# A change to a kernel

A Trainium2 kernel in raw Bass. Each change is traced through the code before it is run; then its result is given, and at the end why.

## The inputs

From the reference program:

~~~python
D_MODEL = 1024
BATCH = 1
SEQ = 256
DEPTH = 2
CTX_LEN = 256
GRID_W = 64
N_EVEN = (DEPTH + 1) // 2
N_ODD = DEPTH // 2
A_GROUPS = 4
A_GROUP_DIM = 128
A_WIDTH = A_GROUPS * A_GROUP_DIM
A_CHUNK = 128
B_HEADS = 4
B_HEAD_DIM = 128
B_WIDTH = B_HEADS * B_HEAD_DIM
B_CONV = 3
GDN_CHUNK = 64
AB_SPLITS = (A_WIDTH, 2 * A_WIDTH, 2 * A_WIDTH + 3 * B_WIDTH, 2 * A_WIDTH + 4 * B_WIDTH,
             2 * A_WIDTH + 4 * B_WIDTH + 2 * B_HEADS)
AB_IN = 2 * A_WIDTH + 4 * B_WIDTH + 4 * B_HEADS
AB_MIX = A_WIDTH + B_WIDTH
C_HEADS = 8
C_NOPE = 128
C_ROPE = 64
C_VDIM = 128
C_Q_LORA = 384
C_KV_LORA = 256
C_IN = C_Q_LORA + C_KV_LORA + C_ROPE
Q_BLOCK = 128
ROPE_THETA = 10000.0
D_FF = 2816
FFN_CONV = 3
EPS = 1e-6
DEPTH_2 = 1
HEAD_DIM = 64
MIX_WIDTH = D_MODEL
N_HEADS_A = (MIX_WIDTH // 2) // HEAD_DIM
N_HEADS_B = (MIX_WIDTH // 2) // HEAD_DIM
D_NOPE = HEAD_DIM
D_ROPE = HEAD_DIM // 2
KV_RANK = 2 * HEAD_DIM
V_DIM = HEAD_DIM
IDX_HEADS = 8
IDX_DIM = HEAD_DIM
TOPK_MAX = 256
def setup_inputs(seed=0):
    out = dict(first_inputs(seed))
    for name, value in second_inputs(seed + 1).items():
        if name != "x":
            out[name + "_2"] = value
    return out
def setup_inputs(seed=0):
    import zlib
    import numpy as np
    out = dict(_drawn_inputs(seed))
    spreads = {}
    factors = {'a_ln_g': 5.429,
     'a_ln_b': 7.828,
     'b_norm_g': 3.759,
     'mla_q_norm_g': 8.0,
     'mla_kv_norm_g': 4.925,
     'kv_norm_g_2': 8.0,
     'norm_cross_g_2': 8.0,
     'norm_mem_g_2': 8.0,
     'norm_mlp_g_2': 9.67,
     'norm_final_g_2': 7.434}
    for name, (base, spread) in spreads.items():
        noise = np.random.default_rng([zlib.crc32(name.encode()), seed]).standard_normal(out[name].shape)
        drawn = base * np.exp(spread * noise) if base else spread * noise
        out[name] = __import__('jax').numpy.asarray(drawn.astype(out[name].dtype))
    for name, factor in factors.items():
        out[name] = (out[name] * factor).astype(out[name].dtype)
    return out
~~~

## The kernel

This version passes the check below. Parts that the changes do not touch are left out, as marked.

~~~python
import math
from contextlib import ExitStack
import concourse.bass as bass
from concourse import mybir
P = 128
D = 1024
KC = D // P
SEQ = 256
T2 = 2 * SEQ
D_FF = 2816
FC = D_FF // P
D_FF_2 = 4096
# ... lines 13 to 219 left out
def two_blocks_kernel(nc, x_in, mem_in, a_head, a_stream, cond_rows, w_stream, cols, gdn_tables, late_tables, ident, ws_t, bs_row, ln_rows, w_uk, w_uv, out):
# ... lines 221 to 224 left out
    with ctx:
# ... lines 226 to 314 left out
        S = place("state", [P, 2, HEADS, P])
# ... lines 316 to 355 left out
        SA = place("pair_small", [P, 4, 3, 2])
        WUK = place("w_uk_sb", [P, 4, P])
        WUV = place("w_uv_sb", [P, 8, 64])
        KCR = place("cross_k", [P, 8, SEQ])
        VC = place("cross_v", [P, 2, 1024])
        KM = place("rope_key_rows", [P, 4, SEQ])
        cursor[0] = late
        QC = place("cross_q", [P, 8, SEQ])
        cursor[0] = late
        AH2 = place("act_high2", [P, 32, SEQ], F32R)
        AL2 = place("act_low2", [P, 32, SEQ], F32R)
        late_end = end - 2 * BLOCK * 4
        cursor[0] = a_ring_at
        WH2 = place("w_high2", [P, 2, BLOCK], F32R)
        cursor[0] = late_end
        WL2 = place("w_low2", [P, 2, BLOCK], F32R)
        cursor[0] = tmp_at
        PB = place("probs", [P, 3, T2])
        PT = place("probs_t", [P, 2, 4, P])
        SX = place("scores", [P, 2, 2, SEQ])
        RT = place("rot", [P, 2, SEQ])
        def slot(n):
            late_block = n - B0["in1"]
            return n % 2 if late_block < 0 else (B0["in1"] % 2, 1 - B0["in1"] % 2, 2, 3)[late_block % 4]
        def slot_before(n):
            late_block = n - B0["in1"]
            return n - 2 if late_block < 2 else B0["in1"] - 1 if late_block < 4 else n - 4
        def lead(name):
            return 2 if B0[name] < B0["in1"] else 3
        def wh(n):
            return WH[:, slot(n), :] if slot(n) < 2 else WH2[:, slot(n) - 2, :]
        def wl(n):
            return WL[:, slot(n), :] if slot(n) < 2 else WL2[:, slot(n) - 2, :]
        PL = [ctx.enter_context(nc.psum_tensor(f"proj{i}", [P, 512], F32)) for i in range(2)]
        BK = [ctx.enter_context(nc.psum_tensor(f"bank{i}", [P, 512], F32)) for i in range(6)]
        MROWS = [BK[1], BK[5]]
        ROWS = [(BK[0], BK[1]), (PL[0], PL[1])]
        SUMS = [BK[i] for i in (0, 2, 3, 4)]
        OUT_BANKS = (PL, BK[0:2])
        def bank(i, a, b):
            return BK[i][:, 0:a * b].rearrange("p (a b) -> p a b", a=a)
        def col(name, j=0):
            return C[:, COL_AT[name] + j:COL_AT[name] + j + 1]
        def gtab(name, j=0, w=P):
            return GTAB[:, GDN_AT[name] + j * w:GDN_AT[name] + (j + 1) * w]
        def ltab(name, j=0, w=SEQ):
            return LTAB[:, LATE_AT[name] + j * w:LATE_AT[name] + (j + 1) * w]
        def sem(name):
            return ctx.enter_context(nc.semaphore(name))
        cols_in, x_ready, gdn_in, ws_in, late_in, uk_in, mem_ready, out_done = map(
            sem, ("cols_in", "x_ready", "gdn_in", "ws_in", "late_in", "uk_in", "mem_ready", "out_done"))
        dn_scaled = sem("dn_scaled")
        a_first = [sem(f"a_first{i}") for i in range(4)]
        a_rows = [sem(f"a_rows{i}") for i in range(4)]
        m_front = sem("m_front")
        w_landed = [sem(f"w_landed{i}") for i in range(4)]
        a_landed = [sem(f"a_landed{i}") for i in range(2)]
        w_high, w_low, pe_done, tile_out, a_used = map(sem, ("w_high_ready", "w_low_ready", "pe_done", "tile_out", "a_used"))
        cond_ready, mod_ready, init, m_sum, m_rows, m_acc = map(
            sem, ("cond_ready", "mod_ready", "init", "m_sum", "m_rows", "m_acc"))
        rows_in = [sem(f"rows_in{i}") for i in range(2)]
        n_sq, n_early, n_ss, n_root, n_std, n_bc, n_xn, n_hi, n_lo = map(sem, ("n_sq", "n_early", "n_ss", "n_root", "n_std", "n_bc", "n_xn", "n_hi", "n_lo"))
        conv_mid, conv_done, silu_done, act_done, act_hi, act_lo = map(sem, ("conv_mid", "conv_done", "silu_done", "act_done", "act_hi", "act_lo"))
        dve_step, act_step = sem("dve_step"), sem("act_step")
        names = ("l2_sq l2_ss l2_log g_fac g_rows g_in g_soft g_tr g_tok g_cs g_cum g_exp gb_r gb_d gb_e gb_at gb_ax gb_q gb_k "
                 "gv_t gv_vb gv_k u_zero lv_ct lv_m lv_m1 lv_x lv_u lv_tu lv_tc uw_ready u_out w_out on_sq on_ss on_root on_std on_bc on_n on_y on_hi y_b "
                 "vt_t vt_out ln_mean ln_sq ln_std ln_r ln_n ln_g ln_v sp_s sp_b sp_y sp_hi y_a").split()
# ... lines 423 to 429 stand in the diff
            def __init__(self, name, heads, key_tiles, per_group, a0, e0, scale):
                self.name, self.heads, self.kt, self.per, self.a0, self.e0 = name, heads, key_tiles, per_group, a0, e0
                self.n, self.scale = 2 * heads, scale
                self.banks = [BK[0], BK[1], PL[0]] if name == "cross" else [BK[0], BK[1], PL[0], PL[1]]
                self.lag = per_group + 3
                self.steps = self.n - per_group + self.lag + 1
        class PairLayer:
            def __init__(self, name, a0, e0, scale):
                self.name, self.a0, self.e0, self.scale = name, a0, e0, scale
                self.n, self.per, self.lag = 8, 4, 9 if name == "dsa" else 7
                self.steps = self.n - self.per + self.lag + 1
                self.pairs = [(0, 4), (1, 5), (2, 6), (3, 7)] if name == "dsa" else [(0, 2), (1, 3), (4, 6), (5, 7)]
        MLA = Layer("mla", 8, 4, 4, 0, 0, 192 ** -0.5)
        DIL = PairLayer("dil", 16, 4, 64 ** -0.5)
        DSA = PairLayer("dsa", 24, 6, 96 ** -0.5)
        CRS = Layer("cross", 4, 2, 2, 32, 8, 256 ** -0.5)
        LAT = slice(SEQ, T2)
        CTX = slice(0, SEQ)
        ROPE1 = [(MQ[:, 8 + i, :], T0["uq"] + 8 + i, "m") for i in range(4)] + [(KR[:, LAT], T0["in1"] + 5, "m")]
        QI, KI, WI, LAT_KV, QR, KRP, QB, KB, QN = 0, 4, 5, 6, 7, 9, 10, 14, 18
        ROPE2_TILES = [*range(QI, QI + 4), KI, QR, QR + 1, KRP, *range(QB, QB + 4), *range(KB, KB + 4)]
        ROPE2 = [(PJ[:, i, :], T0["in2"] + i, "32" if i in (QR, QR + 1, KRP) else "64") for i in ROPE2_TILES]
        SIDE = 16
        TOP_AT, DIL_AT = range(4, 12), 4
        def rope_bank(r0, i):
            return BK[(4 if r0 else 2) + i % 2]
        def rope_at(m):
            return [i for i, tile_ in enumerate(ROPE2_TILES) if tile_ == m - 2]
        def index_at(b):
            return (2 * b, 2 * b + 1) if b < 8 else ()
        def index_bank(c):
            return BK[1 + 2 * (c % 2)]
        def latent_bank(h):
            return BK[2 - 2 * (h % 2)]
        def chunk_tile(k, d):
            return k if d == 0 else 1 - k
        def needs_w(st, q):
            return st > 0 or q not in (0, 3)
        def w_count(st, q):
            return 2 + q + 1 if st else (0, 1, 2, 2)[q]
        def q_decayed(st, q):
            tl, d = q // 2, q % 2
            at = st * SEQ + tl * P
            return QG0[:, tl, :, :] if d == 0 else QKV[:, 0:HEADS, at:at + P]
        GATES, UV_AT, GATE_AT = 12, 13, 21
        ROWS_AT = {18: 0, 20: 1, 22: 2, 23: 3}
        def rows_banks(st, q):
            return ROWS[0] if st == 0 else ROWS[q % 2]
        def squared(j):
            return (SQQ if j < 4 else SQK)[:, j % 4, :]
        def squares(name, k):
            width = NORMS[NORM_I[name]][2]
            if name == "n1_1":
                return SQN[:, k, :]
            if name == "mix":
                return TMP[:, k, CTX]
            return TMP[:, k, :] if width == T2 else TMP[:, k, LAT]
        def sq_count(name, k):
            if name in ("mix", "final1"):
                return NORM_C0["mix"] + 2 * k + (1 if name == "mix" else 2)
            return NORM_C0[name] + k + 1
        HALVES = (slice(0, 64), slice(64, P))
        def first_half(q):
            return HALVES[q % 2]
        def last_half(q):
            return HALVES[1 - q % 2]
        TURNS = [(3, 8), (16, 20)]
# ... lines 497 to 501 left out
        def _(pe):
# ... lines 503 to 546 left out
            def norm_spread(name):
                pe.wait_ge(n_std, NORM_I[name] + 1)
                for t in range(NORMS[NORM_I[name]][2] // P):
                    last = mm(BK[0][:, t * P:(t + 1) * P], STD[:, 8 + t:9 + t].to_broadcast([P, P]), ID[:], start=True, stop=True)
# ... lines 551 to 581 left out
            def rows(st, q):
# ... lines 583 to 591 left out
                for h in range(HEADS):
                    mm(sums[:, h * P:(h + 1) * P], RP[:, tt, d, h:h + 1].to_broadcast([P, P]), ID[:], start=True, stop=True)
                    last = mm(betas[:, h * P:(h + 1) * P], BR[:, tt, d, h:h + 1].to_broadcast([P, P]), ID[:], start=True, stop=True)
# ... lines 595 to 672 left out
            def out_spread(st):
                pe.wait_ge(G["on_std"], st + 1)
                for h in range(HEADS):
                    for t in range(2):
                        last = mm(OUT_BANKS[st][h // 2][:, h % 2 * SEQ + t * P:h % 2 * SEQ + (t + 1) * P], SM[:, 64 + 2 * h + t:65 + 2 * h + t].to_broadcast([P, P]), ID[:], start=True, stop=True)
# ... lines 678 to 919 left out
            def rotate(tiles, r0, some):
                for i in some:
                    x, t, which = tiles[i]
                    pe.wait_ge(tile_out, t + 3)
                    if i >= 2:
                        pe.wait_ge(A["rp_d"], r0 + i - 1)
                    mm(rope_bank(r0, i)[:, 0:SEQ], ltab("perm32" if which == "32" else "perm64", 0, P), x, start=True, stop=True).then_inc(A["rp_m"], 1)
# ... lines 927 to 931 left out
            pe.wait_ge(A["rp_d"], len(ROPE1))
            pe.wait_ge(tile_out, T0["out1"] + 2)
            def attend(ly, scores, values):
                nb = len(ly.banks)
                for a in range(ly.n + 3):
                    if a < ly.n:
                        if ly is MLA and a % 2 == 0:
                            if a >= nb:
                                pe.wait_ge(A["at_p"], a - nb + 2)
                            scores(a, ly.banks[a % nb:a % nb + 2])
                        elif ly is not MLA:
                            pe.wait_ge(A["at_p"], ly.a0 + max(0, a - nb + 1))
                            scores(a // 2, a % 2, ly.banks[a % nb]).then_inc(A["at_s"], 1)
                    if 2 <= a < ly.n + 2:
                        p = a - 2
                        pe.wait_ge(A["at_n"], ly.a0 + p + 1)
                        for k in range(ly.kt):
                            last = nc.tensor.transpose(BK[2 + p % 2][:, k * P:(k + 1) * P], PB[:, p % 3, k * P:(k + 1) * P], ID[:])
                        last.then_inc(A["at_t"], 1)
                    if a >= 3:
                        p = a - 3
                        pe.wait_ge(A["at_pt"], ly.a0 + p + 1)
                        e = p // ly.per
                        if p % ly.per == 0 and ly.e0 + e >= 2:
                            pe.wait_ge(A["at_y"], ly.e0 + e - 1)
                        h, qt = (p // 4 * 2 + p % 2, p // 2 % 2) if ly is MLA else (p // 2, p % 2)
                        values(h, qt, PT[:, p % 2, :, :]).then_inc(A["at_o"], 1)
            def pair_step(ly, a, scores, values):
                if a < ly.n:
                    pe.wait_ge(A["at_m"], ly.a0 + max(0, a - 1))
                    for i in range(2):
                        last = scores(ly.pairs[a // 2][i], a % 2, BK[a % 2][:, i * SEQ:i * SEQ + (1 + a % 2) * P])
                    last.then_inc(A["at_s"], 1)
                if 2 <= a < ly.n + 2:
                    p = a - 2
                    nk = 1 + p % 2
                    pe.wait_ge(A["at_n"], ly.a0 + p + 1)
                    for i in range(2):
                        for k in range(nk):
                            at = i * SEQ + k * P
                            last = nc.tensor.transpose(BK[2 + p % 2][:, (i * nk + k) * P:(i * nk + k + 1) * P], PB[:, p % 3, at:at + P], ID[:])
                    last.then_inc(A["at_t"], 1)
                if 3 <= a < ly.n + 3:
                    p = a - 3
                    e, nk = p // 2, 1 + p % 2
                    pe.wait_ge(A["at_pt"], ly.a0 + p + 1)
                    if ly is DSA:
                        if p == 0:
                            pe.wait_ge(A["at_y"], DSA.e0)
                        if p % 2 == 0 and e >= 2:
                            pe.wait_ge(A["ol_out"], e - 1)
                    elif p == 0:
                        pe.wait_ge(A["at_y"], DIL.e0)
                    for i in range(2):
                        last = values(ly.pairs[e][i], p % 2, PT[:, p % 2, i * nk:(i + 1) * nk, :], nk)
                    last.then_inc(A["at_o"], 1)
            def mla_scores(a, banks):
# ... lines 989 to 992 left out
                for i, o in enumerate(banks):
                    mm(o[:], MQ[HALVES[i], 8 + h // 2, q], KR[HALVES[i], :], start=False, stop=True).then_inc(A["at_s"], 1)
# ... lines 995 to 1000 left out
            project("out1", LAT, SEQ, lambda k: (A["at_y"], k // 2 + 1))
# ... lines 1002 to 1007 left out
            for c, x in ((10, CTX), (8, LAT)):
                for t in range(2):
                    o = BK[0][:, x.start + t * P:x.start + (t + 1) * P]
                    last = mm(o, STD[:, c + t:c + t + 1].to_broadcast([P, P]), ID[:], start=True, stop=True)
# ... lines 1012 to 1021 left out
            def index_logits(b):
                for c in index_at(b):
                    qt, h = c // 8, c % 8
                    po, w = 64 * (h % 2), (1 + c // 8) * P
                    if c >= 2:
                        pe.wait_ge(A["ix_r"], c - 1)
                    mm(index_bank(c)[:, 0:w], PJ[po:po + 64, QI + h // 2, qt * P:(qt + 1) * P], PJ[po:po + 64, KI, 0:w], start=True, stop=True).then_inc(A["ix_l"], 1)
# ... lines 1029 to 1032 left out
            pe.wait_ge(A["rp_d"], r1 + len(ROPE2))
            for qt in range(2):
                last = nc.tensor.transpose(BK[4][:, 8 * qt:8 * qt + 8], PJ[0:8, WI, qt * P:(qt + 1) * P], ID[0:8, 0:8])
            last.then_inc(A["we_t"], 1)
            norm_sum("kv2")
            for b in range(4):
# ... lines 1039 to 1041 left out
                if b == 2:
# ... lines 1043 to 1045 left out
                    last.then_inc(A["ct_t"], 1)
                index_logits(b)
            for j in range(SIDE):
# ... lines 1049 to 1063 left out
                if j == DIL_AT:
                    pe.wait_ge(A["ix_r"], 16)
                    pe.wait_ge(A["ql_out"], 8)
                    pe.wait_ge(A["ct_out"], 1)
                    pe.wait_ge(A["we_ready"], 1)
                    pe.wait_ge(tile_out, T0["xk"] + 2)
                if j >= DIL_AT:
                    pair_step(DIL, j - DIL_AT, dil_scores, dil_values)
            pe.wait_ge(tile_out, T0["out2"] + 2)
            pe.wait_ge(A["km_done"], 4)
# ... lines 1074 to 1082 left out
            def dsa_out(pair):
                pe.wait_ge(A["ol_out"], pair + 1)
                po = 64 * (pair % 2)
                for i in range(2):
                    last = mm(PL[pair // 2][po:po + 64, i * SEQ:(i + 1) * SEQ], WUV[:, DSA.pairs[pair][i], :], OL[:, pair % 2, i, :], start=True, stop=True)
                last.then_inc(A["ol_o"], 1)
            for a in range(DSA.n + 3):
                pair_step(DSA, a, dsa_scores, dsa_values)
# ... lines 1091 to 1093 left out
            def out2_products(part):
                n, t = B0["out2"], T0["out2"]
                for i, (j, k) in enumerate(out2_order[part]):
                    if i == 0:
                        weights(n + j)
                        free_bank(t + j)
                        pe.wait_ge(A["at_y"], DSA.e0 + 1 + part)
# ... lines 1101 to 1126 left out
            project("xo", LAT, SEQ, lambda k: (A["at_y"], CRS.e0 + k // 2 + 1))
# ... lines 1128 to 1214 left out
        def _(pool):
# ... lines 1216 to 1235 left out
                tok = slice(st * SEQ + tl * P, st * SEQ + (tl + 1) * P)
                pool.wait_ge(G["gb_e"], 2 * z + 2)
                if q % 2:
                    pool.wait_ge(G["gb_q"], z)
                    pool.wait_ge(G["gb_k"], 2 * st + tl + 1)
                nc.gpsimd.tensor_tensor(q_decayed(st, q), QKV[:, 0:HEADS, tok], ER[:, z % 2, :, :], ALU.mult).then_inc(G["gb_q"], 1)
            for q in range(4):
                decayed(0, q)
            for st in range(2):
                if st:
                    decayed(1, 0)
                    decayed(1, 1)
                for k, (lev, q) in enumerate(LEVELS):
                    b = k % 2
                    if lev == 0:
                        pool.wait_ge(G["gb_at"], 4 * st + q + 1)
                    if lev < NLEV - 1:
                        pool.wait_ge(G["lv_m"], NSTEP * st + max(0, k - 1))
                        if 2 <= k < 6:
                            pool.wait_ge(G["lv_u"], 4 * st + k - 1)
                        mask = gtab("lev", (NLEV - 1) * (q % 2) + lev, 64).unsqueeze(1).to_broadcast([P, HEADS, 64])
                        nc.gpsimd.tensor_tensor(CT[:, b, :, :], AT[:, q, :, :], mask, ALU.mult).then_inc(G["lv_ct"], 1)
                    if st and k in (4, 6):
                        decayed(1, k // 2)
                    if st == 0 and k == 8:
                        pool.wait_ge(m_acc, 2 + 2 * MOD_IN)
                        nc.gpsimd.memset(TU[:, 0:2, :, :], 0.0)
                        pool.wait_ge(G["gb_q"], 4)
                        pool.dma_start(LNR[:], ln_rows.rearrange("p (a b c) -> p a b c", a=2, b=4)).then_inc(ws_in, 16)
                    if st == 0 and k == 12:
                        nc.gpsimd.memset(TU[:, 2:4, :, :], 0.0).then_inc(G["u_zero"], 1)
                    if st == 0 and k == 9:
                        pool.dma_start(WS[:], ws_t).then_inc(ws_in, 16)
                    if st == 0 and k == 10:
                        pool.dma_start(BS[:], bs_row).then_inc(ws_in, 16)
                    if st and k in (8, 10, 12, 14):
                        t = k // 2 - 4
                        x = slice(t * P, (t + 1) * P)
                        pool.wait_ge(G["sp_b"], t + 1)
                        nc.gpsimd.tensor_tensor(UV[:, 0:4, x], UV[:, 0:4, x], UV[:, 4:8, x], ALU.mult).then_inc(G["sp_y"], 1)
                    if st == 0 and 24 <= k < 28:
                        t = k - 24
                        x = UV[:, 4:8, t * P:(t + 1) * P]
                        pool.wait_ge(ws_in, 48)
                        pool.wait_ge(G["ln_g"], t + 1)
                        nc.gpsimd.tensor_tensor(x, x, LNR[:, 1, :, :], ALU.add).then_inc(G["ln_v"], 1)
            for d in range(2):
                pool.wait_ge(sc_s[d], 3)
            for t in range(4):
                tok = slice(t * P, (t + 1) * P)
                pool.wait_ge(G["sp_hi"], t + 1)
                nc.gpsimd.tensor_tensor(HL[:, 0:4, tok], UV[:, 0:4, tok], HH[:, 0:4, tok], ALU.subtract).then_inc(G["y_a"], 1)
            sum_early("n2_0")
            pool.wait_ge(n_lo, NORM_S0["n2_0"] + KC)
            pool.dma_start(CB1[:], cond_rows).then_inc(rows_in[1], 16)
            sum_early("n1_1")
            pool.wait_ge(tile_out, T0["dn0"] + KC + 2)
            pool.dma_start(LTAB[:], late_tables).then_inc(late_in, 16)
            pool.wait_ge(n_xn, NORM_X0["n1_1"] + 8)
            pool.dma_start(X[:, :, CTX], mem_in).then_inc(mem_ready, 16)
            sum_early("n2_1")
            sum_early("mix", "final1")
            pool.wait_ge(tile_out, T0["dn1"] + KC + 2)
            pool.dma_start(WUK[:], w_uk).then_inc(uk_in, 16)
            pool.dma_start(WUV[:], w_uv).then_inc(uk_in, 16)
            nc.gpsimd.memset(KM[:], 0.0).then_inc(A["km_zero"], 1)
            pool.wait_ge(A["km_zero"], 1)
            pool.wait_ge(A["rp_d"], len(ROPE1) + ROPE2_TILES.index(KRP) + 1)
# ... lines 1304 to 1309 stand in the diff
        PJF = PJ[:].rearrange("p a b -> p (a b)")
        QCF = QC[:].rearrange("p a b -> p (a b)")
        QKVF = QKV[:].rearrange("p a b -> p (a b)")
        XF = X[:].rearrange("p a b -> p (a b)")
        MODF = MOD[:].rearrange("p a b c d -> p (a b c d)")
        NORM_OUT = {"cq": (CQH, CQL), "ckv": (CKH, CKL)}
        def norm_src(name, k):
            if name == "cq":
                return CQ[:, k, :]
            if name == "ckv":
                return CKV[:, k, :]
            if name == "kv2":
                return PJ[:, LAT_KV, :]
            if name == "mem":
                return X[:, k, CTX]
            return X[:, k, :] if NORMS[NORM_I[name]][2] == T2 else X[:, k, LAT]
        def norm_dst(name, k, low):
            if name in NORM_OUT:
                return NORM_OUT[name][low][:, k, :]
            x = CTX if name in ("mem", *UNSCALED) else LAT if NORMS[NORM_I[name]][2] == SEQ else slice(0, T2)
            return (HL if low else HH)[:, k, x]
        def streams(name):
            return [(CTX, 0), (LAT, 1)] if NORMS[NORM_I[name]][2] == T2 else [(CTX, 1)]
        @block.scalar
        def _(act):
            f = nc.scalar.activation
            steps = [0]
            def link(ins):
                steps[0] += 1
                ins.then_inc(act_step, 1)
                act.wait_ge(act_step, steps[0])
            def split(n, off=0):
                if n >= NBLK:
                    return
                act.wait_ge(w_landed[n % 4], 16 * (n // 4 + 1) + 4 * off)
                if n >= 2:
                    act.wait_ge(pe_done, DONE_BLOCK[slot_before(n)] + off)
                f(wh(n), RAW[:, n % 4, :], ACT.Copy).then_inc(w_high, 1)
            def done(t, off=0):
                act.wait_ge(pe_done, DONE_TILE[t] + off)
            def norm_start(name):
                i = NORM_I[name]
                f(SM[:, 32 + i:33 + i], col("one"), ACT.Sqrt)
                if NORM_S0[name]:
                    act.wait_ge(n_lo, NORM_S0[name])
                if i:
                    act.wait_ge(n_xn, NORM_X0[name])
            def square(name, k, ready):
                act.wait_ge(*ready)
                f(squares(name, k), norm_src(name, k), ACT.Square).then_inc(n_sq, 1)
            def norm_root(name):
                i = NORM_I[name]
                width = NORMS[i][2]
                features = {"cq": 384, "ckv": 256, "kv2": 128}.get(name, D)
                act.wait_ge(n_ss, i + 1)
                for t in range(width // P):
                    last = f(STD[:, t:t + 1], SUMS[t][:, 0:1], ACT.Sqrt, scale=1.0 / features, bias=col("eps"))
                last.then_inc(n_root, 1)
            def norm_high(name, some=None):
                _, nch, width = NORMS[NORM_I[name]]
                if name not in SPLIT:
                    return
                for k in some or range(nch):
                    act.wait_ge(n_xn, NORM_X0[name] + k + 1)
                    if name in MODULATED:
                        layer, part = MODULATED[name]
                        act.wait_ge(mod_ready, {"n1_0": 1, "n2_0": 2}.get(name, 3))
                        for x, s in streams(name):
# ... lines 1378 to 1432 left out
                f(SM[:, j:j + 1], col("one"), ACT.Copy).then_inc(tile_out, 1)
# ... lines 1434 to 1443 left out
            def gate_rows():
# ... lines 1445 to 1447 left out
                link(f(GT[32:40, :], PL[0][32:40, :], ACT.Sigmoid))
                f(SM[:, 2:3], col("one"), ACT.Copy).then_inc(tile_out, 1)
                link(f(GB[0:8, :], GA[0:8, :], ACT.Abs))
                link(f(GB[0:8, :], GB[0:8, :], ACT.Exp, scale=-1.0))
# ... lines 1452 to 1648 left out
            def attend(ly, out_bank, out_chunks):
                for a in range(ly.steps):
                    w = ly.kt * P
                    if 2 <= a < ly.n + 2:
                        p = a - 2
                        act.wait_ge(A["at_t"], ly.a0 + p + 1)
                        if ly.a0 + p >= 2:
                            act.wait_ge(A["at_o"], ly.a0 + p - 1)
                        f(PT[:, p % 2, 0:ly.kt, :], BK[2 + p % 2][:, 0:w].rearrange("p (k q) -> p k q", k=ly.kt), ACT.Copy).then_inc(A["at_pt"], 1)
                    if a < ly.n:
                        r = a % 3
                        act.wait_ge(A["at_m"], ly.a0 + a + 1)
                        if ly.a0 + a >= 3:
                            act.wait_ge(A["at_t"], ly.a0 + max(0, a - 2))
                        f(PB[:, r, 0:w], ly.banks[a % len(ly.banks)][:, 0:w], ACT.Exp, scale=STD[:, 10 + a % 2:11 + a % 2] if ly is CRS else ly.scale, bias=SM[:, 20 + r:21 + r], accum_out=SM[:, 24 + r:25 + r]).then_inc(A["at_p"], 1)
                    if a >= ly.lag and (a - ly.lag) % ly.per == 0:
                        e = (a - ly.lag) // ly.per
                        act.wait_ge(A["at_o"], ly.a0 + ly.per * (e + 1))
                        f(out_chunks(HH, e), out_bank(e), ACT.Copy).then_inc(A["at_hi"], 1)
            def pair_step(ly, a, out_bank, out_chunk):
                if 2 <= a < ly.n + 2:
                    p = a - 2
                    nk = 1 + p % 2
                    act.wait_ge(A["at_t"], ly.a0 + p + 1)
                    act.wait_ge(A["at_o"], ly.a0 + p - 1)
                    f(PT[:, p % 2, 0:2 * nk, :], BK[2 + p % 2][:, 0:2 * nk * P].rearrange("p (k q) -> p k q", k=2 * nk), ACT.Copy).then_inc(A["at_pt"], 1)
                if a < ly.n:
                    r, w = a % 3, (1 + a % 2) * P
                    act.wait_ge(A["at_m"], ly.a0 + a + 1)
                    act.wait_ge(A["at_t"], ly.a0 + max(0, a - 2))
                    for i in range(2):
                        last = f(PB[:, r, i * SEQ:i * SEQ + w], SX[:, a % 2, i, 0:w], ACT.Exp, bias=SA[:, 1, r, i:i + 1], accum_out=SA[:, 2, r, i:i + 1])
                    last.then_inc(A["at_p"], 1)
                if ly is DSA and a >= 5 and a % 2 == 1 and (a - 5) // 2 < 4:
                    e = (a - 5) // 2
                    act.wait_ge(A["at_o"], ly.a0 + 2 * e + 2)
                    if e >= 2:
                        act.wait_ge(A["ol_o"], e - 1)
                    f(OL[:, e % 2, :, :], BK[4 + e % 2][:, 0:T2].rearrange("p (i q) -> p i q", i=2), ACT.Copy).then_inc(A["ol_out"], 1)
                if a >= ly.lag and (a - ly.lag) % ly.per == 0:
                    e = (a - ly.lag) // ly.per
                    if ly is DSA:
                        act.wait_ge(A["ol_o"], 2 * e + 2)
                    else:
                        act.wait_ge(A["at_o"], ly.a0 + 4 * e + 4)
                    f(out_chunk(HH, e), out_bank(e), ACT.Copy).then_inc(A["at_hi"], 1)
# ... lines 1695 to 1709 left out
            def index_relu(b):
                for c in index_at(b):
                    w = (1 + c // 8) * P
                    act.wait_ge(A["ix_l"], c + 1)
                    if c >= 2:
                        act.wait_ge(A["ix_a"], c - 1)
                    f(RL[:, c % 2, 0:w], index_bank(c)[:, 0:w], ACT.Relu).then_inc(A["ix_r"], 1)
            norm_start("kv2")
            square("kv2", 0, (tile_out, T0["in2"] + LAT_KV + 3))
            for b in range(4):
# ... lines 1720 to 1722 left out
                if b == 3:
# ... lines 1724 to 1727 left out
                    act.wait_ge(A["ct_t"], 1)
                    f(CTK[:], BK[5][:, 0:SEQ].rearrange("p (k c) -> p k c", k=2), ACT.Copy).then_inc(A["ct_out"], 1)
                index_relu(b)
            for j in range(SIDE):
# ... lines 1732 to 1747 left out
                if j >= DIL_AT:
                    pair_step(DIL, j - DIL_AT, lambda e: BK[4 + e][:].rearrange("p (c q) -> p c q", c=2), lambda h, e: h[:, 4 + 2 * e:6 + 2 * e, LAT])
            for a in range(DSA.steps):
                pair_step(DSA, a, lambda e: PL[e][:].rearrange("p (c q) -> p c q", c=2), lambda h, e: h[:, e:e + 3:2, LAT])
# ... lines 1752 to 1778 left out
        def _(dve):
            v = nc.vector
            steps = [0]
            def link(ins):
                steps[0] += 1
                ins.then_inc(dve_step, 1)
                dve.wait_ge(dve_step, steps[0])
# ... lines 1786 to 1790 left out
            def modulation(first, n, b=None):
                bias = C[:, COL_AT["ada_b"] + first:COL_AT["ada_b"] + first + n].unsqueeze(2).to_broadcast([P, n, 2])
                o = MODF[:, 2 * first:2 * (first + n)].rearrange("p (m s) -> p m s", s=2)
                products = o if b is None else BK[b][:, 0:2 * n].rearrange("p (m s) -> p m s", s=2)
                return v.tensor_tensor(o, products, bias, ALU.add)
            def gains(layer, which):
                at = COL_AT["norm1" if which == 0 else "norm2"] + KC * layer
                g = C[:, at:at + KC].unsqueeze(2).to_broadcast([P, KC, 2])
                return v.scalar_tensor_tensor(GM[:, layer, which, :, :], MOD[:, layer, 3 * which + 1, :, :], 1.0, g, ALU.add, ALU.mult)
            def norm_factor(name):
# ... lines 1801 to 1803 left out
                v.reciprocal(STD[:, 8:8 + nt], STD[:, 0:nt]).then_inc(n_std, 1)
            def norm(name):
# ... lines 1806 to 1820 left out
                for k in range(nch):
                    src = norm_src(name, k)
                    o = TMP[:, k, 0:width] if name in SPLIT else src
                    if name in MODULATED:
                        for x, s in streams(name):
                            ins = v.scalar_tensor_tensor(o[:, x], src[:, x], GM[:, layer, part // 3, k, s:s + 1], BK[0][:, x], ALU.mult, ALU.mult)
                    else:
                        gain = {"cq": "mla_q", "ckv": "mla_kv"}.get(name, name)
                        ins = v.scalar_tensor_tensor(o, src, col(gain, k), BK[0][:, 0:width], ALU.mult, ALU.mult)
# ... lines 1830 to 1834 left out
            def two_norms():
# ... lines 1836 to 1839 left out
                link(v.reciprocal(STD[:, 8:10], STD[:, 0:2]))
# ... lines 1841 to 1844 left out
                link(v.reciprocal(STD[:, 18:20], STD[:, 2:4]))
# ... lines 1846 to 1860 left out
            def add(name, m, gate, width, it=0, per=0):
# ... lines 1862 to 1864 left out
                for x, s in ([(CTX, 0), (LAT, 1)] if width == T2 else [(LAT, 1)]):
                    o = XF[:, ds(m * T2 + x.start + per * T2 * it, SEQ)]
                    y = PL[t % 2][:, x if width == T2 else CTX]
                    if gate is None:
# ... lines 1869 to 1887 left out
            link(modulation(A_COLS, A_FIRST - A_COLS))
# ... lines 1889 to 1917 left out
            def triangles(st, q):
# ... lines 1919 to 1923 left out
                link(v.tensor_tensor(dt, dt, rows_banks(st, q)[1][:].rearrange("p (a b) -> p a b", a=HEADS), ALU.mult))
# ... lines 1925 to 1931 left out
            for t in range(GATES, 24):
# ... lines 1933 to 1942 left out
                if t == 14:
                    dve.wait_ge(G["g_in"], 1)
                    link(v.scalar_tensor_tensor(GA[0:8, :], GA[0:8, :], 0.0, GB[0:8, :], ALU.max, ALU.add))
# ... lines 1946 to 1951 left out
                if t == 16:
                    cum, total = GC[:, :, :, 0:4], GC[:, :, :, 4:8]
                    by_q, by_k = (LR[:, :, 4 * i:4 * i + 4].unsqueeze(2).to_broadcast([P, 4, 2, HEADS]) for i in range(2))
# ... lines 1955 to 1958 left out
                    link(v.tensor_copy(GC[:], BK[1][:, 0:64].rearrange("p (t d r) -> p t d r", t=4, d=2)))
                    v.tensor_tensor(RP[:], cum, by_q, ALU.add)
                    link(v.tensor_tensor(CP[:], cum, by_k, ALU.subtract))
# ... lines 1962 to 1965 left out
            def last_modulations(k):
                if k == 3:
                    dve.wait_ge(m_acc, 2 + 2 * MOD_IN)
                    link(modulation(A_FIRST, MOD_IN))
# ... lines 1970 to 1972 left out
            def keys(st, k):
                for tl, at in enumerate(TURNS[st]):
                    if k - at in (1, 2):
                        y = 2 * st + tl
                        dve.wait_ge(G["gv_t"], y + 1)
                        for d in range(2):
                            o, factor = ((KBG, BE), (KD, EK))[k - at - 1]
                            last = v.tensor_tensor(o[:, 2 * tl + d, :, :], PL[1][:].rearrange("p (a b) -> p a b", a=HEADS),
                                                   factor[:, y, d, :].unsqueeze(2).to_broadcast([P, HEADS, P]), ALU.mult)
                        last.then_inc(G["gv_k"], 1)
            def spatial_gate(k):
# ... lines 1984 to 1986 left out
                if k == 19:
                    dve.wait_ge(G["ln_std"], 1)
                    v.reciprocal(SM[:, 58:62], SM[:, 58:62]).then_inc(G["ln_r"], 1)
# ... lines 1990 to 2003 left out
            def out_factor(st):
                dve.wait_ge(G["on_root"], st + 1)
                v.reciprocal(SM[:, 64:72], SM[:, 64:72]).then_inc(G["on_std"], 1)
# ... lines 2007 to 2021 left out
            for st in range(2):
                eye = gtab("eye", 0, 64).unsqueeze(1).to_broadcast([P, HEADS, 64])
# ... lines 2024 to 2072 left out
                for k in range(2):
# ... lines 2074 to 2079 left out
                    for d in range(2 if n < 3 else 0):
                        dve.wait_ge(sc_s[d], n + 1)
                        if n:
                            dve.wait_ge(sc_sd[d], n)
                            ins = v.tensor_tensor(S[:, d, :, :], SD[:, d, :, :], bank(2 + d, 4, P), ALU.add)
# ... lines 2085 to 2087 left out
                    for d in range(2):
# ... lines 2089 to 2092 left out
                        ins = v.tensor_copy(o, new) if k == 0 else v.tensor_tensor(o, o, new, ALU.add)
# ... lines 2094 to 2152 left out
            def down(layer, width):
                name = f"dn{layer}"
                if layer == 0:
                    for m in range(KC):
                        if m == KC - 1:
                            dve.wait_ge(m_acc, 2 + 2 * STREAMED)
                            link(modulation(A_FIRST + MOD_IN + MOD_UP, STREAMED - MOD_IN - MOD_UP))
# ... lines 2160 to 2166 left out
                            if j < STREAMED:
                                mod_tile(j, CB1, PROD1)
                    return
                with dve.Fori(0, 2) as i:
                    for m in range(4):
                        for k in range(3):
                            low(B0[name] + 3 * m + k + lead(name), 12 * i)
                        add(name, m, 11, width, i, 4)
            def rest(name, first=0, last=None):
                for b in range(first, last or next(n for s, n, _ in STAGES if s == name)):
                    low(B0[name] + b + lead(name))
            project("out0", T2, 2)
            norm("n2_0")
            up(0, AH0, AL0, T2)
            dve.wait_ge(m_acc, 2 + 2 * (MOD_IN + MOD_UP))
            link(modulation(A_FIRST + MOD_IN, MOD_UP))
            down(0, T2)
            dve.wait_ge(mod_ready, 3)
            norm("n1_1")
            low(B0["in1"] + 2)
            rest("in1", 0, 4)
            norm("cq")
            rest("in1", 4)
            norm("ckv")
            rest("uq")
            norm("mem")
            rest("ukv_k")
            def rotate(tiles, r0, some):
                for i in some:
                    x, _, which = tiles[i]
                    cos, sin = ("cm", "sm") if which == "m" else ("c" + which, "s" + which)
                    dve.wait_ge(A["rp_m"], r0 + i + 1)
                    v.tensor_tensor(RT[:, i % 2, :], rope_bank(r0, i)[:, 0:SEQ], ltab(sin), ALU.mult)
                    link(v.tensor_tensor(x, x, ltab(cos), ALU.mult))
                    v.tensor_tensor(x, x, RT[:, i % 2, :], ALU.add).then_inc(A["rp_d"], 1)
            dve.wait_ge(late_in, 16)
            dve.wait_ge(n_lo, NORM_S0["mem"] + KC)
            rotate(ROPE1, 0, range(len(ROPE1)))
            rest("ukv_v")
            def attend(ly, out_bank, out_chunks):
                for a in range(ly.steps):
                    w = ly.kt * P
                    if a < ly.n:
                        r = a % 3
                        dve.wait_ge(A["at_s"], ly.a0 + a + 1)
                        link(v.tensor_reduce(SM[:, 16 + r:17 + r], ly.banks[a % len(ly.banks)][:, 0:w], AXES.X, ALU.max))
                        if ly is CRS:
                            v.tensor_scalar(SM[:, 20 + r:21 + r], SM[:, 16 + r:17 + r], STD[:, 10 + a % 2:11 + a % 2], -1.0, ALU.mult, ALU.mult).then_inc(A["at_m"], 1)
                        else:
                            v.tensor_scalar(SM[:, 20 + r:21 + r], SM[:, 16 + r:17 + r], -ly.scale, None, ALU.mult).then_inc(A["at_m"], 1)
                    if 1 <= a <= ly.n:
                        p = a - 1
                        r = p % 3
                        dve.wait_ge(A["at_p"], ly.a0 + p + 1)
                        link(v.reciprocal(SM[:, 28 + r:29 + r], SM[:, 24 + r:25 + r]))
                        v.tensor_scalar(PB[:, r, 0:w], PB[:, r, 0:w], SM[:, 28 + r:29 + r], None, ALU.mult).then_inc(A["at_n"], 1)
                    if a >= ly.lag and (a - ly.lag) % ly.per == 0:
                        e = (a - ly.lag) // ly.per
                        dve.wait_ge(A["at_hi"], ly.e0 + e + 1)
                        v.tensor_tensor(out_chunks(HL, e), out_bank(e), out_chunks(HH, e), ALU.subtract).then_inc(A["at_y"], 1)
            def pair_step(ly, a, out_bank, out_chunk, mask):
                if a < ly.n:
                    r, w = a % 3, (1 + a % 2) * P
                    sx = SX[:, a % 2, :, 0:w]
                    dve.wait_ge(A["at_s"], ly.a0 + a + 1)
                    link(v.scalar_tensor_tensor(sx, BK[a % 2][:].rearrange("p (i k) -> p i k", i=2)[:, :, 0:w], ly.scale, mask(a % 2)[:, 0:w].unsqueeze(1).to_broadcast([P, 2, w]), ALU.mult, ALU.add))
                    link(v.tensor_reduce(SA[:, 0, r, :], sx, AXES.X, ALU.max))
# ... lines 2234 to 2244 stand in the diff
                    v.tensor_tensor(out_chunk(HL, e), out_bank(e), out_chunk(HH, e), ALU.subtract).then_inc(A["at_y"], 1)
            attend(MLA, lambda e: BK[4 + e % 2][:, 0:512].rearrange("p (c q) -> p c q", c=2), lambda h, e: h[:, 2 * e:2 * e + 2, LAT])
            project("out1", SEQ, 8)
            norm("n2_1")
            up(1, AH1, AL1, SEQ)
            down(1, SEQ)
            two_norms()
            causal = LTAB[:, LATE_AT["causal"]:LATE_AT["causal"] + 2 * SEQ].rearrange("p (t k) -> p t k", t=2)
            r1 = len(ROPE1)
            for m in range(22):
                low(B0["in2"] + m + lead("in2"))
                rotate(ROPE2, r1, rope_at(m) if m >= 2 else ())
                if m < 20:
                    continue
                for k in range(4 * (m - 20), 4 * (m - 20) + 4):
                    x = X[:, k, LAT]
                    v.scalar_tensor_tensor(x, x, col("final1", k), BK[0][:, LAT], ALU.mult, ALU.mult).then_inc(n_xn, 1)
            def index_sum(b):
                for c in index_at(b):
                    qt, h = c // 8, c % 8
                    dve.wait_ge(A["ix_r"], c + 1)
                    if c:
                        dve.wait_ge(A["ix_a"], c)
                    ix, rl = IX[:, qt, 0:(1 + qt) * P], RL[:, c % 2, 0:(1 + qt) * P]
                    if h == 0:
                        ins = v.tensor_scalar(ix, rl, WE[:, qt, h:h + 1], None, ALU.mult)
                    else:
                        ins = v.scalar_tensor_tensor(ix, rl, WE[:, qt, h:h + 1], ix, ALU.mult, ALU.add)
                    ins.then_inc(A["ix_a"], 1)
            for b in range(4):
                low(B0["in2_v"] + b + lead("in2_v"))
                if b == 0:
                    dve.wait_ge(A["we_t"], 1)
                    v.tensor_scalar(WE[:], BK[4][:, 0:16].rearrange("p (t h) -> p t h", t=2), 8 ** -0.5 * 64 ** -0.5, None, ALU.mult).then_inc(A["we_ready"], 1)
                    dve.wait_ge(A["we_ready"], 1)
                    norm("kv2")
                index_sum(b)
            for j in range(SIDE):
                low((B0["xk"] + j if j < 8 else B0["xv"] + j - 8) + lead("xk"))
                index_sum(4 + j)
                if j == TOP_AT[0]:
                    dve.wait_ge(A["ix_a"], 16)
                    for qt in range(2):
                        ins = v.tensor_tensor(IX[:, qt, 0:(1 + qt) * P], IX[:, qt, 0:(1 + qt) * P], causal[:, qt, 0:(1 + qt) * P], ALU.add)
                    link(ins)
                if j in TOP_AT:
                    v.max(M8[:, 0, :], IX[:, 0, 0:P])
                    link(v.max(M8[:, 1, :], IX[:, 1, :]))
                    v.match_replace(IX[:, 0, 0:P], M8[:, 0, :], IX[:, 0, 0:P], TAKEN)
                    link(v.match_replace(IX[:, 1, :], M8[:, 1, :], IX[:, 1, :], TAKEN))
                if j == TOP_AT[-1] + 1:
                    for qt in range(2):
                        ins = v.tensor_scalar(AM[:, qt, 0:(1 + qt) * P], IX[:, qt, 0:(1 + qt) * P], -2e38, NEG, ALU.is_gt, ALU.mult)
                    link(ins)
                    for qt in range(2):
                        ins = v.tensor_tensor(AM[:, qt, 0:(1 + qt) * P], AM[:, qt, 0:(1 + qt) * P], causal[:, qt, 0:(1 + qt) * P], ALU.add)
                    link(ins)
                if j >= DIL_AT:
                    pair_step(DIL, j - DIL_AT, lambda e: BK[4 + e][:].rearrange("p (c q) -> p c q", c=2), lambda h, e: h[:, 4 + 2 * e:6 + 2 * e, LAT],
                              lambda qt: ltab("dneg", qt))
            for a in range(DSA.steps):
                pair_step(DSA, a, lambda e: PL[e][:].rearrange("p (c q) -> p c q", c=2), lambda h, e: h[:, e:e + 3:2, LAT], lambda qt: AM[:, qt, :])
            def unscaled(name, then):
                for m in range(KC + 1):
                    if m < KC:
                        add(name, m, None, SEQ)
                        low(B0[name] + m + lead(name))
                    if m:
# ... lines 2313 to 2315 left out
            for s in range(8):
                low(B0["xq"] + s + lead("xq"))
                if s == 5:
                    dve.wait_ge(n_root, NORM_I["cross"] + 1)
                    link(v.reciprocal(STD[:, 8:10], STD[:, 0:2]))
# ... lines 2321 to 2334 left out
            for s in range(4):
                up2_tile(s, 0)
                if s == 1:
                    dve.wait_ge(n_root, NORM_I["mlp"] + 1)
                    link(v.reciprocal(STD[:, 10:12], STD[:, 0:2]))
# ... lines 2340 to 2375 left out
~~~

## The check

Each version is built for the chip and then run in the instruction-level simulator with its race detector on. The run must end, and the outputs must be finite and agree with the reference within bounds. A version can fail by a data race, a semaphore race, a deadlock, NaN or inf, wrong values, a read of memory that it has not written, or a refusal by the build. The simulator fills memory that was never written with NaN and refuses most reads of bytes that still belong to an earlier tile.

## Change 1, to the kernel above

~~~diff
--- before.py
+++ after.py
@@ -423,7 +423,7 @@
         G = {n: sem(n) for n in names}
         sc_w, sc_v, sc_s, sc_state, sc_o, sc_out, sc_sd = ([sem(f"{n}{d}") for d in range(2)] for n in (
             "scan_w", "scan_v", "scan_s", "scan_state", "scan_o", "scan_out", "scan_sd"))
-        names = ("rp_m rp_d at_s at_m at_p at_n at_t at_pt at_o at_hi at_y ol_out ol_o ix_l ix_r ix_a km_zero km_done we_t we_ready ct_t ct_out "
+        names = ("rp_m rp_d at_s at_m at_p at_r at_n at_t at_pt at_o at_hi at_y ol_out ol_o ix_l ix_r ix_a km_zero km_done we_t we_ready ct_t ct_out "
                  "ql_m ql_out").split()
         A = {n: sem(n) for n in names}
         class Layer:
@@ -1304,6 +1304,15 @@
             for i in range(4):
                 rows = slice(32 * i, 32 * i + 32)
                 nc.gpsimd.tensor_copy(KM[rows, i, :], PJ[rows, KRP, :]).then_inc(A["km_done"], 1)
+            pool.wait_ge(A["km_done"], 4)
+            for ly in (DIL, DSA):
+                for p in range(ly.n):
+                    r, w = p % 3, (1 + p % 2) * P
+                    pool.wait_ge(A["at_r"], (DIL.n if ly is DSA else 0) + p + 1)
+                    pool.wait_ge(A["at_p"], ly.a0 + p + 1)
+                    pool.wait_ge(A["at_n"], ly.a0 + p)
+                    pb = PB[:, r, :].rearrange("p (i k) -> p i k", i=2)[:, :, 0:w]
+                    nc.gpsimd.tensor_tensor(pb, pb, SA[:, 3, r, :].unsqueeze(2).to_broadcast([P, 2, w]), ALU.mult).then_inc(A["at_n"], 1)
             for name in ("cross", "mlp", "final2"):
                 sum_early(name)
         UVF = UV[:].rearrange("p a b -> p (a b)")
@@ -2234,11 +2243,9 @@
                     v.tensor_scalar(SA[:, 1, r, :], SA[:, 0, r, :], -1.0, None, ALU.mult).then_inc(A["at_m"], 1)
                 if 1 <= a <= ly.n:
                     p = a - 1
-                    r, w = p % 3, (1 + p % 2) * P
+                    r = p % 3
                     dve.wait_ge(A["at_p"], ly.a0 + p + 1)
-                    link(v.reciprocal(SA[:, 3, r, :], SA[:, 2, r, :]))
-                    pb = PB[:, r, :].rearrange("p (i k) -> p i k", i=2)[:, :, 0:w]
-                    v.tensor_tensor(pb, pb, SA[:, 3, r, :].unsqueeze(2).to_broadcast([P, 2, w]), ALU.mult).then_inc(A["at_n"], 1)
+                    v.reciprocal(SA[:, 3, r, :], SA[:, 2, r, :]).then_inc(A["at_r"], 1)
                 if a >= ly.lag and (a - ly.lag) % ly.per == 0:
                     e = (a - ly.lag) // ly.per
                     dve.wait_ge(A["at_hi"], ly.e0 + e + 1)
~~~

### Trace

1. Hunks in order.
 - Names: semaphore `at_r` joins the `A` dictionary.
 - Pool: after the four `KM` copies it waits `km_done` 4. It then runs 8 DIL and 8 DSA trips, each waiting `at_r`, `at_p` and `at_n`, multiplying `PB` slot r by `SA[:, 3, r, :]` in place and incrementing `at_n`.
 - DVE `pair_step`: the link around the reciprocal and the multiply with its `at_n` increment go. The reciprocal of `SA[:, 2, r, :]` now increments `at_r`.

2. Semaphore budget. Groups before the long list come to 54, the G list is 56, the scan list is 14, and A grows from 24 to 25. The printed ones total 149, against the 256 semaphores the Trainium skill ("Trainium Architecture — The Big Picture") gives per core, of which some are reserved. `at_r` is new and starts at zero.

3. Operand legality. `PB` is `[P, 3, T2]`, so `PB[:, r, :]` split into i=2 gives `[P, 2, 256]`, cut to w = 128 or 256. `SA[:, 3, r, :]` is `[P, 2]`, broadcast to `[P, 2, w]`. Both come from `place`, as SBUF operands; GpSimd has no PSUM access and none is asked of it. Pool already runs `tensor_tensor` with a broadcast mask against `AT`. ACT writes `PB[:, r, i * SEQ:i * SEQ + w]` for i = 0, 1, exactly the elements the product reads, so no unwritten column enters.

4. `at_r` values. Only DVE increments it, once per p: DIL gives 1..8 and DSA 9..16. Pool waits 0+p+1 for DIL (1, then 4 at p=3, 8 at p=7), and 8+p+1 for DSA (9..16). Counts match. MLA and CRS use `attend`, with `SM` and no `at_r`.

5. `at_n` now has two incrementing engines. MLA on DVE supplies 1..16, DIL 17..24 and DSA 25..32 come from Pool, and CRS 33..40 from DVE. Can Pool increment while DVE still has MLA increments to make? Pool DIL p=0 waits `at_n` 16+0, which needs all sixteen MLA products complete, so PE's waits 1..16 see only DVE. Pool DSA p=0 waits 24, its own total. Every later trip waits for the preceding increment.

6. The other handover: can CRS increment before Pool's 32nd? DVE in CRS a=1 waits `at_p` 33. ACT reaches that exp only after `at_t` 32+0. PE's 32nd transpose follows `pe.wait_ge(A["at_n"], ly.a0 + p + 1)` = 24+7+1 = 32. Hence DVE's 33rd is behind Pool's 32nd, and no wait can be met by mixed increments.

7. Is `PB` safe between ACT, Pool and PE? First trip, DIL p=0: exp writes slot 0 after `at_t` 16, so MLA's transposes have read it; Pool waits `at_p` 17; PE waits `at_n` 17. Middle trip p=3, slot 0 again: ACT waits `at_t` 16+1 = 17, i.e. p=0 transposed, which was behind Pool's `at_n` 17. Last, DSA p=7, slot 1: ACT waits `at_t` 24+5 = 29, covering p=4. At the DIL-to-DSA seam ACT waits `at_t` 24 for a = 0, 1, 2. The ring of three keeps its order.

8. `SA[:, 3, r]` used to be read by DVE and is now read by Pool, so its overwrite is a new hazard. DVE's reciprocal for DIL p=3 waits `at_p` 20. That exp waited `at_t` 17, whose transpose waited `at_n` 17, which Pool raised when its product for p=0 completed. DSA p=0 overwrites slot 0 last read by DIL p=6: `at_p` 25 follows `at_t` 24, then `at_n` 24. The write-after-read is covered transitively, and the read is behind `at_r`, an increment carried by the reciprocal itself.

9. `SA[:, 2, r]` is written by ACT's `accum_out` and read by the reciprocal. Formerly `at_n` came from a DVE product after that read. Now exp p=3 goes `at_t` 17, `at_n` 17, Pool's wait `at_r` 1, reciprocal of p=0 complete. The extra hop still includes the read.

10. Waits lost on DVE: one link per p. The Trainium skill ("VectorE: DVE Perf Modes") warns that a same-engine read-after-write needs a semaphore. The link fed `SA[:, 3]` to the next product; that consumer has moved to Pool. The next DVE instruction is either the `out_chunk` subtraction, on other buffers, or the next step's mask and scale. `SA[:, 0]` to `SA[:, 1]` is still linked by the reduce. `SX[:, a % 2]` at step a needs exp a−2 finished: step a−1 waited `at_p` for p = a−2, and that wait remains. `link` counts are formed in the same Python run as the increments, so one fewer link leaves them consistent.

11. Can the ring deadlock? For DIL a=2, PE first issues scores 2 after `at_m` 17, then waits `at_n` 17. Pool needs `at_r` 1 from DVE step 1, which needs `at_p` 17 and `at_s` 18; PE issued score 1 at its own step 1. ACT exp 0 needs `at_m` 17 from DVE step 0. No edge returns to PE's blocked transpose. ACT at a=3 does PT for p=1 (`at_t` 18), then exp 3 (`at_t` 17); both are produced by earlier PE steps. For the last trip DVE step 8 issues the reciprocal of p=7 before the `at_hi` wait at lag 9 (DSA) and after none at lag 7 that needs p=7: DIL lag 7, e=0 needs `at_o` 20, i.e. p=3.

12. Pool's position. Before the loop it waits `rp_d` up to `KRP` and copies `KM`, done in the `in2` rotations ahead of DIL. After the loop comes `sum_early("cross")`. Would something need that sum before DSA ends? The out2 products wait `at_y` of DSA parts, and the cross stage follows the out2 additions. The bodies of `sum_early` are left out, but the printed order puts cross after DSA.

13. GpSimd's warning on cores: consecutive Pool instructions are no barrier when partitions cross cores. Each product reads and writes its own partitions, and the `at_n` wait separates successive ones.

14. Reuse of the regions after DSA. `PB` shares `tmp_at` and `SA` may share with later buffers. Pool's last access is finished at `at_n` 32, before PE transposes p=7 and thus before `at_o` 32 and the last `at_y`, on which out2 and everything later depends. CRS's exp also waits `at_t` 32.

15. Weighing. No fault found. The riskiest new access is DVE's overwrite of `SA[:, 3, r, :]` while Pool may read it; it is closed by `act.wait_ge(A["at_t"], ly.a0 + max(0, a - 2))` together with PE's `at_n` wait. The expected result is that the version passes; what remains open lies in left-out lines.

Verdict before the run: it passes the check (chance of passing: 90 in 100).

### Result

The version passed the check. It also gave the right result on a Trainium2 chip.

## Why change 1 passed

A near version failed with a data race:

~~~text
RaceCondition: Serialization hazard (Pool instruction with Q7 core 0 reading SBUF partitions 32-47 then Pool instruction with Q7 core 2 reading SBUF partitions 32-47): the earlier instruction is Pool instruction #123 and engine Pool is only synchronized with Pool instructions through #121 when the current instruction issues; two Q7 cores both reading, or both writing, the same 16 SBUF partitions at the same time can corrupt data and hang the Pool engine (seen on trn2 hardware). Make the Pool engine wait for the earlier instruction's completion before it issues the current one.
Earlier instruction:
[cut]
~~~

From that version to this one:

~~~diff
--- before.py
+++ after.py
@@ -1305,4 +1305,5 @@
                 rows = slice(32 * i, 32 * i + 32)
                 nc.gpsimd.tensor_copy(KM[rows, i, :], PJ[rows, KRP, :]).then_inc(A["km_done"], 1)
+            pool.wait_ge(A["km_done"], 4)
             for ly in (DIL, DSA):
                 for p in range(ly.n):
@@ -1310,4 +1311,5 @@
                     pool.wait_ge(A["at_r"], (DIL.n if ly is DSA else 0) + p + 1)
                     pool.wait_ge(A["at_p"], ly.a0 + p + 1)
+                    pool.wait_ge(A["at_n"], ly.a0 + p)
                     pb = PB[:, r, :].rearrange("p (i k) -> p i k", i=2)[:, :, 0:w]
                     nc.gpsimd.tensor_tensor(pb, pb, SA[:, 3, r, :].unsqueeze(2).to_broadcast([P, 2, w]), ALU.mult).then_inc(A["at_n"], 1)
~~~

The easiest place to break was the seam on Pool between the four `KM` copies and the first product. In a Pool compute instruction the Q7 cores are counted from the operand's start partition, which is how the message can name core 0 on partitions 32-47. The copy with i = 1 takes `rows` 32 to 63, so core 0 reads `PJ` partitions 32-47. A product starts at partition 0, so core 2 reads `PB` and `SA` on 32-47.

Two cores reading the same 16 partitions at once is the hazard in the near version's message. That version had no wait on the copies' completion before the product: `at_r` comes from DVE, `at_p` from ACT, and neither follows the copies. The message does not print the instructions; #123 is likely the i = 1 copy and #121 the `KM` memset behind `km_zero`.

`pool.wait_ge(A["km_done"], 4)` holds the first product until all four copies complete. The second added line, on `at_n`, cannot order this pair, since at the first product it waits for 16, which MLA's products on DVE supply. Products all start at partition 0, so their core maps agree. What dropping the `at_n` line alone would do is not run.

The rule on two readers comes from the message; the GPSIMD page warns only of stale reads across cores.

The trace in hindsight. The forecast was right, but the trace never tested the copy-to-product seam. Step 13 came nearest and compared only products with products; step 12 mentions the `KM` copies without their core map or the `km_done` wait. Step 15 therefore names another access as riskiest, although its `at_t` and `at_n` chain does hold.
Step 10 is false in "The next DVE instruction is either the `out_chunk` subtraction, on other buffers, or the next step's mask and scale": during DIL, `low(...)` and, for j up to 12, the top-k or `AM` mask code come between pair steps; `index_sum(4 + j)` emits nothing there, since `index_at` is empty from 8 on.
Step 11 is false in "both are produced by earlier PE steps": `at_t` 17 comes from PE step 2, but `at_t` 18 comes from PE step 3, the same step number as ACT's. The conclusion stands, because ahead of `at_t` 18 the pair step on PE waits for `at_m` 18 and `at_n` 18, which do not depend on ACT's step 3.
The 149 semaphores and the `at_r`, `at_n`, `at_p` and `at_t` values recount correctly. Step 12 rests on the left-out body of `sum_early`, step 14 partly on left-out placements; the pass settles both for this version in the simulator.

To carry over. When work moves onto Pool, compare each new instruction's start partition with those of the Pool instructions before it; where different Q7 cores touch the same 16 partitions, even only reading, find the Pool wait on the earlier one's completion.
